# A change to a kernel

A Trainium2 kernel in raw Bass. Each change is traced through the code before it is run; then its result is given, and at the end why.

## The inputs

From the reference program:

~~~python
D_MODEL = 1024
BATCH = 1
SEQ = 512
DEPTH = 1
CHUNK = 64
ATT_HEADS = 8
ATT_KV_HEADS = 2
HEAD_DIM = 64
WINDOW = 128
WIN_CHUNKS = WINDOW // CHUNK
ATT_WIDTH = ATT_HEADS * HEAD_DIM
KV_WIDTH = ATT_KV_HEADS * HEAD_DIM
SSD_INNER = D_MODEL
SSD_HEAD_DIM = 64
SSD_HEADS = SSD_INNER // SSD_HEAD_DIM
SSD_GROUPS = 2
SSD_STATE = 64
CONV_WIDTH = 4
SSD_CONV_DIM = SSD_INNER + 2 * SSD_GROUPS * SSD_STATE
DT_MIN = 0.001
DT_MAX = 0.1
N_EXPERT_GROUPS = 4
EXPERTS_PER_GROUP = 8
N_EXPERTS = N_EXPERT_GROUPS * EXPERTS_PER_GROUP
TOP_K_INNER = 2
D_FF_EXPERT = 256
PLE_DIM = 256
LN_EPS = 1e-5
RMS_EPS = 1e-5
DN_ALPHA = (2 * DEPTH) ** 0.25
DN_BETA = (8 * DEPTH) ** -0.25
NEG_INF = -1e30
IN_PROJ_DIM = ATT_WIDTH + 2 * KV_WIDTH + SSD_INNER + SSD_CONV_DIM + SSD_HEADS + 2 * D_MODEL
kernel_name = 'hybrid_swa_ssd_hmoe_deepnorm'
~~~

The reference program's inputs, by name, type and shape:

~~~text
x: float32 [1, 512, 1024]
p: float32 [1, 1, 512, 256]
ln0_w: float32 [1024]
ln0_b: float32 [1024]
w_in: float32 [1, 1024, 5136]
b_gate: float32 [1, 2, 1024]
conv_w: float32 [1, 4, 1280]
conv_b: float32 [1, 1280]
dt_bias: float32 [1, 16]
a_log: float32 [1, 16]
d_skip: float32 [1, 16]
ssd_norm_w: float32 [1, 1024]
sinks: float32 [1, 8]
w_out_attn: float32 [1, 512, 1024]
w_out_ssd: float32 [1, 1024, 1024]
w_out: float32 [1, 1024, 1024]
ln1_w: float32 [1, 1024]
ln1_b: float32 [1, 1024]
w_router_group: float32 [1, 1024, 4]
b_router_group: float32 [1, 4]
w_router_expert: float32 [1, 1024, 32]
b_router_expert: float32 [1, 32]
w_exp_gate: float32 [1, 4, 8, 1024, 256]
w_exp_up: float32 [1, 4, 8, 1024, 256]
w_exp_down: float32 [1, 4, 8, 256, 1024]
w_ple: float32 [1, 256, 1024]
w_ple_gate: float32 [1, 1024, 1024]
b_ple_gate: float32 [1, 1024]
ln2_w: float32 [1, 1024]
ln2_b: float32 [1, 1024]
~~~

## The kernel

This version passes the check below. Parts that the changes do not touch are left out, as marked.

~~~python
from contextlib import ExitStack
import concourse.bass as bass
from concourse import mybir
ALU = mybir.AluOpType
ACT = mybir.ActivationFunctionType
F32 = mybir.dt.float32
F32R = mybir.dt.float32r
I32 = mybir.dt.int32
U32 = mybir.dt.uint32
AX = mybir.AxisListType
P = 128
D = 1024
S = 512
NT = S // P
KD = D // P
HEADS, HD = 8, 64
SSDH, SP, SN = 16, 64, 64
CONV_W = 4
XBC = 1280
NX = XBC // P
COL_KV, COL_Z, COL_XBC, COL_DT, COL_GATE = 512, 768, 1792, 3072, 3088
NG, NPG, NE, FF = 4, 8, 32, 256
PLE = 256
ALPHA = 2.0 ** 0.25
LN_EPS = 1e-5
RMS_EPS = 1e-5
NEG = -1e30
SLOTS, SLOT = 12, 2048
CAP = 64
EXTRA = 2 * S // CAP - 1
PAIRS = NE // 2
MORE_PAIRS = (EXTRA + 1) // 2
ROWS = (PAIRS + MORE_PAIRS) * 2 * CAP
ZERO_DMAS = (ROWS - NE * CAP) // P // 2
PS = 256
def stream_order(aps):
    w_in = aps["w_in"][0].rearrange("(k p) n -> p k n", p=P)
    def cols(c):
        return [(w_in[:, :, c:c + 256], slice(0, P), "kn", slice(0, 256))]
    out = [cols(COL_XBC + 256 * s) for s in range(5)]
    out += [cols(COL_KV)]
    for s in range(2):
        out.append([(w_in[:, :, 256 * g + 64 * (2 * s + j):][:, :, 0:64], slice(0, P), "kn",
                     slice(128 * j + 64 * g, 128 * j + 64 * g + 64)) for j in range(2) for g in range(2)])
    out += [cols(COL_Z + 256 * s) for s in range(4)]
    def gates(s):
        return [cols(COL_GATE + 256 * s), cols(COL_GATE + D + 256 * s)]
    for s in range(4):
        out += gates(s)
    woa = aps["w_out_attn"][0].rearrange("(g s j d) n -> g s d j n", g=2, s=2, j=2)
    for s in range(2):
        out.append([(woa[g, s], slice(64 * g, 64 * g + 64), "kN", slice(0, D)) for g in range(2)])
    def rows(w, s):
        return [(w[256 * s:256 * s + 256, :].rearrange("(k p) n -> p k n", p=P), slice(0, P), "kN",
                 slice(0, D))]
    out += [rows(aps["w_out_ssd"][0], s) for s in range(4)]
    out += [rows(aps["w_out"][0], s) for s in range(4)]
    assert len(out) == len(SLOT_OF)
    return out
SEQ_XBC, SEQ_KV, SEQ_Q, SEQ_Z, SEQ_WOA, SEQ_WOS, SEQ_WO = (0, 5, 6, 8, 20, 22, 26)
SEQ_GATE = (12, 14, 16, 18)
PROJ = 20
HI_OF = [(4, 5, 8, 9, 10, 11)[seq % 6] if seq < 12 else 4 + seq % 2 for seq in range(PROJ)]
H_SLOT = 6
SLOT_OF = [seq % 4 for seq in range(PROJ)] + [*range(10)]
GATE_SLOT = 8
def uses():
    out = [("pe_xbc", 2 * s + 2) for s in range(5)] + [("pe_kv", 2)] + [("pe_q", 2), ("pe_q", 4)]
    return out + [("pe_z", 2 * s + 2) for s in range(4)] + [("pe_g", 2 * s + 2) for s in range(8)]
USED = uses()
FREED = USED[:PROJ - 4] + [USED[q] for q in (16, 17, 18, 19, 18, 19, 19, 19)] + [("ys_read", 2), ("ys_read", 4)]
MOE_FREED = ([("pe_ya", KD)] * 2 + [("pe_ys", KD)] * 4 + [("pe_mix", 2 * NT)] * 4 + [("ys_read", KD)] * 2)
RING = SLOTS * SLOT
ARENA = 28600
RANKS_AFTER = 2
H1_PARTS = (((2, 3 * NT), (3, 3 * NT)), ((0, 3 * NT + 1),), ((1, 3 * NT + 2),), ())
def gate_of(g):
    return g // 4 * 2 + g % 2, g % 4 // 2
def psum_plan(sems):
    units = []
    def unit(key, banks, *free):
        units.append((key, banks, [(sems[n], v) for n, v in free]))
    for i in range(NT):
# ... lines 84 to 96 left out
    def z(n):
        unit(("z", n), 1, ("z_read", n + 1))
    def sc(n):
        unit(("sc", n), 2, ("sc_read", n + 1))
# ... lines 101 to 110 left out
    def gate():
        g = next(gates)
        unit(("g", g), 1, ("g_read", g + 1))
    def chunk_in(c):
        unit(("xt", c), 2, ("xt_read", c + 1))
        unit(("cb", c), 2, ("cb_act", c + 1), ("cb_dve", c + 1))
# ... lines 117 to 151 left out
    place, holder, at = {}, [[] for _ in range(8)], 0
# ... lines 153 to 156 left out
        need = {}
# ... lines 158 to 168 left out
def block_kernel(nc, aps, out):
    with ExitStack() as ctx:
        def sem(name):
            return ctx.enter_context(nc.semaphore(name))
        with nc.sbuf_tensor("ring_r", [P, RING], F32R) as ring_r, nc.sbuf_tensor("arena_r", [P, ARENA], F32R) as arena_r:
            pass
        ring_words = ctx.enter_context(nc.sbuf_tensor("ring", [P, RING], F32))
        arena = ctx.enter_context(nc.sbuf_tensor("arena", [P, ARENA], F32))
        place = [0]
        def region(n):
            a = place[0]
            place[0] += n
            return a
        def at(base, n, parts=(0, P)):
            if base < RING:
                return ring_words[parts[0]:parts[0] + parts[1], base:base + n]
            return arena[parts[0]:parts[0] + parts[1], base - RING:base - RING + n]
        def shaped(base, pattern, rounded=False, **k):
            n = 1
            for v in k.values():
                n *= v
            if rounded:
                words = ring_r[:, base:base + n] if base < RING else arena_r[:, base - RING:base - RING + n]
            else:
                words = at(base, n)
            return words.rearrange(pattern, **k)
        R_RING = region(SLOTS * SLOT)
        R_T = region(4096)
        R_DT = region(2 * KD * 16)
        R_H, R_Z = region(4096), region(4096)
        R_X = region(5120)
        R_Y = region(2048)
        R_A = region(7168)
# ... lines 202 to 242 left out
        base = shaped(R_H, "p (i n) -> p i n", i=NT, n=D)
# ... lines 244 to 253 left out
        eout = shaped(R_Y, "p (b n) -> p b n", b=2, n=D)
# ... lines 255 to 271 left out
        R_SM = region(192)
# ... lines 273 to 275 left out
        rw = [shaped(R_A + 5120 + NT * NE * j, "p (i n) -> p i n", i=NT, n=NE) for j in range(6)]
        rv = [at(region(NT), NT) for _ in range(12)]
        iota_e = at(region(NE), NE)
        cnt = [at(R_A + 5888 + NE * j, NE) for j in range(6)]
        ctlf = at(region(EXTRA + 2), EXTRA + 2)
        second = shaped(R_A + 5120, "p (i r) -> p i r", i=NT, r=2 * P)
        iota_c = at(R_DT, 2 * P)
        rowf = shaped(region(2 * NT), "p (i c) -> p i c", i=NT, c=2)
        mva = shaped(region(2 * NT), "p (i n) -> p i n", i=NT, n=2)
        sums = shaped(region(4 * NT), "p (i n) -> p i n", i=NT, n=4)
        rowsU = ctx.enter_context(nc.sbuf_tensor("rowsU", [P, 2 * NT], U32))
        ctl = ctx.enter_context(nc.sbuf_tensor("ctl", [P, EXTRA + 2], I32))
        psum = ctx.enter_context(nc.psum_tensor("psum", [P, 8, 512], F32))
        y_dram = nc.dram_tensor("y_rows", [ROWS, D], F32).ap()
        slot_in = [sem(f"slot_in{s}") for s in range(SLOTS)]
        s_aT_mm = sem("aT_mm")
        s_aT_sb = sem("aT_sb")
        s_acs_exp = sem("acs_exp")
        s_act_stats = sem("act_stats")
        s_act_sums = sem("act_sums")
# ... lines 296 to 317 left out
        s_exp_done = sem("exp_done")
        s_fin_ready = sem("fin_ready")
        s_g_read = sem("g_read")
        s_gu_mm = sem("gu_mm")
        s_h1T_read = sem("h1T_read")
        s_h1_ready = sem("h1_ready")
        s_h1_hi = sem("h1_hi")
        s_h1_lo = sem("h1_lo")
        s_iota_c = sem("iota_c")
        s_hT_read = sem("hT_read")
        s_h_ready = sem("h_ready")
        s_kv_read = sem("kv_read")
        s_lmat_exp = sem("lmat_exp")
        s_ln0_in = sem("ln0_in")
        s_ln1_in = sem("ln1_in")
        s_ln2_in = sem("ln2_in")
        s_m_ready = sem("m_ready")
        s_mix_read = sem("mix_read")
        s_mix_ready = sem("mix_ready")
        s_nmax_ready = sem("nmax_ready")
        s_onehot_a = sem("onehot_a")
        s_rowf_moved = sem("rowf_moved")
        s_onehot_ready = sem("onehot_ready")
        s_out_st = sem("out_st")
        s_pT_read = sem("pT_read")
        s_p_in = sem("p_in")
        s_par_in = sem("par_in")
        s_par_read = sem("par_read")
# ... lines 346 to 406 left out
        s_y_act = sem("y_act")
        s_y_dve = sem("y_dve")
# ... lines 409 to 426 left out
        y_st = [sem(f"y_st{b}") for b in range(2)]
        plan, plan_last = psum_plan(sems)
        def bank(key, n=512, banks=1):
            b = plan[key][0]
            flat = psum[:, b:b + banks, :].rearrange("p b n -> p (b n)")
            return flat[:, 0:n]
# ... lines 433 to 439 left out
        def landings(slot, seq):
            return sum(len(loads[q]) for q in range(seq + 1) if SLOT_OF[q] == slot)
        def arrived(eng, seq):
            eng.wait_ge(slot_in[SLOT_OF[seq]], 16 * landings(SLOT_OF[seq], seq))
        def w_parts(seq):
            return ring_parts[:, HI_OF[seq]], ring_parts[:, SLOT_OF[seq]]
        def z_part(n):
            i, c = 2 * (n % 2), 256 * (n // 2)
            return sz[:, i:i + 2, c:c + 256]
        def expert_slot(parity, half, w):
            return 6 * parity + 3 * half + w
        def expert_slot_in(eng, former, parity, half, w):
            s = expert_slot(parity, half, w)
            eng.wait_ge(slot_in[s], former * 16 + 16 * (landings(s, len(loads) - 1) + 1))
        block = ctx.enter_context(nc.Block())
        @block.sync
        def _(sp):
# ... lines 457 to 474 left out
            def gate_slice(s):
                sp.dma_start(pgw[s % 2], w_pg[:, :, PS * s:PS * (s + 1)]).then_inc(pgw_in[s % 2], 16)
# ... lines 477 to 511 left out
            with sp.Fori(0, MORE_PAIRS) as j:
                with sp.If(pairs > j):
                    sp.wait_ge(s_y_mm, j + PAIRS)
                    for half in range(2):
                        e = sp.value_load(ctl[0:1, bass.ds(j * 2 + half, 1)], min_val=0, max_val=NE - 1)
# ... lines 517 to 525 left out
        def _(pool):
            steps = [0]
            def link(ins):
                steps[0] += 1
                ins.then_inc(s_pool_step, 1)
                pool.wait_ge(s_pool_step, steps[0])
            g = nc.gpsimd
            pool.dma_start(ln_w, aps["ln0_w"].rearrange("(a n) -> a n", a=1).broadcast_to([P, D])).then_inc(s_ln0_in, 16)
            pool.dma_start(ln_b, aps["ln0_b"].rearrange("(a n) -> a n", a=1).broadcast_to([P, D])).then_inc(s_ln0_in, 16)
            link(g.memset(ones, 1.0))
            g.affine_select(out=ident, in_=ones, pattern=[[1, P]], compare_op=ALU.is_equal, fill=0.0, base=0,
                            channel_multiplier=-1).then_inc(s_consts, 1)
            g.affine_select(out=upper, in_=ones, pattern=[[1, P]], compare_op=ALU.is_ge, fill=0.0, base=0,
                            channel_multiplier=-1).then_inc(s_consts, 1)
            g.affine_select(out=upstrict, in_=ones, pattern=[[1, P]], compare_op=ALU.is_gt, fill=0.0, base=0,
                            channel_multiplier=-1).then_inc(s_consts, 1)
            g.iota(iota_e, pattern=[[1, NE]], base=0, channel_multiplier=0,
                   allow_small_or_imprecise_dtypes=True).then_inc(s_consts, 1)
            for dst, name in ((dt_bias, "dt_bias"), (a_row, "a_log"), (dskip, "d_skip"), (sink, "sinks"),
                              (rbias[:, 0:NG], "b_router_group"), (rbias[:, NG:36], "b_router_expert")):
                pool.dma_start(dst, aps[name].broadcast_to([P, dst.shape[1]])).then_inc(s_small_in, 16)
            dist, mask = xs[:, 8, 0:256], xs[:, 9, 0:256]
            link(g.iota(dist, pattern=[[-1, 256]], base=P, channel_multiplier=1, allow_small_or_imprecise_dtypes=True))
# ... lines 549 to 552 left out
            zt = shaped(R_Y, "p (r n) -> p r n", r=2, n=D)
            pool.wait_ge(s_dist_in, 1)
            g.memset(zt, 0.0).then_inc(s_zero_set, 1)
            pool.wait_ge(s_zero_set, 1)
            def last_normed(x, w, b, norms):
                pool.wait_ge(s_scaled, norms)
                link(g.tensor_tensor(x, x, w, ALU.mult))
                g.tensor_tensor(x, x, b, ALU.add).then_inc(s_last_normed, 1)
            pool.wait_ge(s_ln0_in, 32)
            last_normed(h[:, NT - 1, :], ln_w, ln_b, 1)
            def rest(seq):
                hi, lo = w_parts(seq)
                pool.wait_ge(s_w_hi, seq + 1)
                g.tensor_tensor(lo, ring[:, SLOT_OF[seq]], hi.bitcast(F32), ALU.subtract).then_inc(s_w_lo, 1)
            for seq in range(2):
                rest(seq)
            zview_y = y_dram[NE * CAP:ROWS].rearrange("(p r) n -> p r n", p=P)
            for r in range(0, zview_y.shape[1], 2):
                pool.dma_start(zview_y[:, r:r + 2, :], zt).then_inc(s_zeroed, 16)
            for seq in range(2, 8):
                rest(seq)
            pool.wait_ge(s_pe_hT, 2 * NT)
            for i in range(NT):
                g.tensor_scalar(h[:, i, :], h[:, i, :], ALPHA, None, ALU.mult).then_inc(s_ah_ready, 1)
            for seq in range(8, PROJ):
                rest(seq)
            pool.wait_ge(s_pe_dt, 1)
            g.iota(iota_c, pattern=[[1, 2 * P]], base=0, channel_multiplier=0,
                   allow_small_or_imprecise_dtypes=True).then_inc(s_iota_c, 1)
            pool.wait_ge(s_pe_yT, NT)
            for dst, name, landed in ((A1w, "ln1_w", s_ln1_in), (A1b, "ln1_b", s_ln1_in), (bple, "b_ple_gate", s_bple_in)):
                pool.dma_start(dst, aps[name].broadcast_to([P, D])).then_inc(landed, 16)
            pool.dma_start(p_in, p_v).then_inc(s_p_in, 16)
            pool.wait_ge(s_h1_ready, NT)
            for dst, name in ((A1w, "ln2_w"), (A1b, "ln2_b")):
                pool.dma_start(dst, aps[name].broadcast_to([P, D])).then_inc(s_ln2_in, 16)
            for i in range(NT):
                g.tensor_scalar(base[:, i, :].rearrange("p (n k) -> p k n", k=KD), h1[:, i], ALPHA, None, ALU.mult)\
                    .then_inc(s_ah1_ready, 1)
            pool.wait_ge(s_rows_ready, 2)
            pool.wait_ge(s_blocks_stored, 1)
            for i in range(NT):
                for c in range(2):
                    g.indirect_dma_start(
                        out=ygat[:, i, c, :], out_offset=None, in_=y_dram,
                        in_offset=bass.IndirectOffsetOnAxis(ap=rowsU[:, 2 * i + c:2 * i + c + 1], axis=0),
                        bounds_check=ROWS - 1, oob_is_err=False).then_inc(y_gath[i], 16)
            pool.wait_ge(s_ln2_in, 32)
            last_normed(base[:, NT - 1, :], A1w, A1b, 2)
        @block.tensor
        def _(pe):
            mm, tr = nc.tensor.matmul, nc.tensor.transpose
            def opened(key, n=512, banks=1):
                for s, v in plan[key][1]:
                    pe.wait_ge(s, v)
                return bank(key, n, banks)
# ... lines 609 to 622 left out
            pe.wait_ge(s_hT_read, 2 * NT)
            def thrice(o, w_hi, w_lo, h_hi, h_lo, first, last, h_stationary=False):
                for j, (a, b) in enumerate(((w_hi, h_hi), (w_hi, h_lo), (w_lo, h_hi)) if not h_stationary else
                                           ((h_hi, w_hi), (h_hi, w_lo), (h_lo, w_hi))):
                    t = mm(o, a, b, start=(first and j == 0), stop=(last and j == 2))
                return t
            def proj(o, seq, columns, signal):
                pe.wait_ge(s_w_lo, seq + 1)
                w_hi, w_lo = w_parts(seq)
                for k in range(KD):
                    t = thrice(o, w_hi[:, k, columns], w_lo[:, k, columns], hT_hi[:, k, :], hT_lo[:, k, :],
                               k == 0, k == KD - 1)
                t.then_inc(signal, 1)
            def proj_tokens(o, seq, columns, i):
                pe.wait_ge(s_w_lo, seq + 1)
                w_hi, w_lo = w_parts(seq)
                ts = slice(i * P, (i + 1) * P)
                for k in range(KD):
                    t = thrice(o, w_hi[:, k, columns], w_lo[:, k, columns], hT_hi[:, k, ts], hT_lo[:, k, ts],
                               k == 0, k == KD - 1, h_stationary=True)
                return t
            def tile_of(n):
                return slice((n % 2) * P, (n % 2 + 1) * P)
# ... lines 646 to 668 left out
            def scores(n):
                i, hf = divmod(n, 2)
                w = 256 if i else P
                if n == 0:
                    pe.wait_ge(s_kv_read, 2)
                    pe.wait_ge(s_q_read, 4)
                o = opened(("sc", n), D, 2).rearrange("p (m w) -> p m w", m=4)
                for m in (0, 2, 1, 3):
                    g = (m // 2) * HD
                    t = mm(o[:, m, 0:w], qT[g:g + HD, 2 * hf + m % 2, i * P:(i + 1) * P],
                           kT[g:g + HD, (i + 1) * P - w:(i + 1) * P], start=True, stop=True)
                t.then_inc(s_pe_sc, 1)
            def zproj(n):
                o = opened(("z", n))
                for j in range(2):
                    t = proj_tokens(o[:, 256 * j:256 * (j + 1)], SEQ_Z + n // 2, slice(0, 256), 2 * (n % 2) + j)
                t.then_inc(s_pe_z, 1)
            def probs_t(n):
                i = n // 2
                kt = 2 if i else 1
                pe.wait_ge(s_prob_ready, n + 1)
                o = opened(("pt", n), D, 2).rearrange("p (m w t) -> p m w t", m=4, w=2)
                for m in range(4):
                    for w in range(kt):
                        t = tr(o[:, m, w, :], prob[:, m, w * P:(w + 1) * P], ident)
                t.then_inc(s_pe_pt, 1)
# ... lines 695 to 708 left out
            def gate():
                g = next(gate_units)
                n, b = gate_of(g)
                proj(opened(("g", g)), SEQ_GATE[n // 2] + b, tile_of(n), s_pe_g)
# ... lines 713 to 723 left out
            def chunk_in(c):
# ... lines 725 to 734 left out
                mm(o[:, 256:272], upper, dta[:, c, :], start=True, stop=True)
                mm(o[:, 272:288], ones, dta[:, c, :], start=True, stop=True).then_inc(s_pe_cb, 1)
            chunk_in(0)
            for c in range(NT):
                ts = slice(c * P, (c + 1) * P)
                def seg(q):
                    o = opened(("seg", c, q))
                    for m in range(4):
                        hh = 4 * q + m
                        t = mm(o[:, m * P:(m + 1) * P], dta[:, c, hh:hh + 1].broadcast_to([P, P]), upper,
                               start=True, stop=True)
                    t.then_inc(s_pe_seg, 1)
# ... lines 747 to 819 left out
            def route(o, i):
                pe.wait_ge(s_wsmall_in, 16 * 3)
                pe.wait_ge(s_h1T_read, i + 1)
                for k in range(KD):
                    t = mm(o[:, 36 * i:36 * i + 36], h1T[:, i, k, :], w_rt[:, k, :], start=(k == 0),
                           stop=(k == KD - 1))
                return t
# ... lines 827 to 860 left out
            def gathered(o, q, k, width):
                for i in range(NT):
                    mm(o, h_hi[i][:, k, :], onehot[q % 2][:, i, 0:width], start=(i == 0), stop=False)
                    t = mm(o, h_lo[:, i, k, :], onehot[q % 2][:, i, 0:width], start=False, stop=(i == NT - 1))
                return t
            def fetch(q, part):
                n = 4 * q + part
                pe.wait_ge(s_xgT_sb, n - 1)
                o = psum[:, 2 + 5 * (part % 2), :].rearrange("p (k t) -> p k t", k=2)
                for k in range(2):
                    t = gathered(o[:, k, :], q, 2 * part + k, 2 * P)
                t.then_inc(s_xT_mm, 1)
            def gate_up(former, parity, buf, columns, copied):
                for half in range(2):
                    expert_slot_in(pe, former, parity, half, 0)
                    expert_slot_in(pe, former, parity, half, 1)
                pe.wait_ge(s_xgT_sb, copied)
                for k in range(KD):
                    for half in range(2):
                        s = expert_slot(parity, half, 0)
                        c = columns + half * CAP
                        t = mm(psum[sides[half], parity, :], xgT[buf][:, k, c:c + CAP], ring[:, s:s + 2, k, :],
                               start=(k == 0), stop=(k == KD - 1))
                t.then_inc(s_gu_mm, 1)
            def down(p, former, parity):
# ... lines 886 to 888 left out
                if not (isinstance(p, int) and p == 0):
                    pe.wait_ge(s_y_act, p)
                    pe.wait_ge(s_y_dve, p)
                for b in range(2):
                    for k in range(2):
# ... lines 894 to 898 left out
            def act_t(p, parity):
                pe.wait_ge(s_eact_sb, p + 1)
                if not (isinstance(p, int) and p == 0):
                    pe.wait_ge(s_aT_sb, p)
                o = psum[:, 3, 0:256].rearrange("p (k t) -> p k t", k=2)
                for k in range(2):
                    t = tr(o[:, k, :], eact[:, parity, k * P:(k + 1) * P], ident)
                t.then_inc(s_aT_mm, 1)
# ... lines 907 to 928 left out
            with pe.Fori(0, MORE_PAIRS) as j:
                with pe.If(pairs > j):
                    pe.wait_ge(s_onehot_ready, j + PAIRS // 2 + 1)
                    for part in range(4):
                        pe.wait_ge(s_xgT_sb, j * 4 + 2 * PAIRS + part - 1)
                        o = psum[:, 2 + 5 * (part % 2), :].rearrange("p (k t) -> p k t", k=2)
                        for k in range(2):
# ... lines 936 to 942 left out
        def _(act):
            A = nc.scalar.activation
            def copy(dst, src):
                return nc.scalar.copy(dst, src)
            sums_made = [0]
            def summed(ins):
                sums_made[0] += 1
                ins.then_inc(s_act_sums, 1)
                act.wait_ge(s_act_sums, sums_made[0])
            def tile_stats(x, i, scratch):
                total, minus_mean, squares = (sums[:, i, j:j + 1] for j in range(3))
                summed(A(scratch, x, ACT.Copy, accum_out=total))
                A(mva[:, i, 0:1], total, ACT.Copy, scale=1.0 / D)
                summed(A(minus_mean, total, ACT.Copy, scale=-1.0 / D))
                summed(A(scratch, x, ACT.Square, bias=minus_mean, accum_out=squares))
                A(mva[:, i, 1:2], squares, ACT.Copy, scale=1.0 / D).then_inc(s_act_stats, 1)
            def scaled(x, norms):
                act.wait_ge(s_roots, norms)
                A(x, x, ACT.Identity, scale=rv[1][:, NT - 1:NT], bias=rv[3][:, NT - 1:NT]).then_inc(s_scaled, 1)
            act.dma_start(par_rows[0:40], aps["conv_w"][0].rearrange("w (n p) -> (w n) p", p=P)).then_inc(s_par_in, 16)
            act.dma_start(par_rows[40:50], aps["conv_b"].rearrange("l (n p) -> (l n) p", p=P)).then_inc(s_par_in, 16)
# ... lines 964 to 968 left out
            def part(seq):
                arrived(act, seq)
                if seq >= 6:
                    name, value = USED[seq - 6 if seq < 14 else seq - 2]
                    act.wait_ge(sems[name], value)
                copy(w_parts(seq)[0], ring[:, SLOT_OF[seq]]).then_inc(s_w_hi, 1)
            part(0)
            part(1)
# ... lines 977 to 982 left out
            act.wait_ge(s_wsmall_in, 16 * 3)
            copy(w_dt_hi, w_dt).then_inc(s_wdt_split, 1)
            for n in range(NX):
                if n % 2:
# ... lines 987 to 993 left out
            act.wait_ge(s_pe_dt, 1)
            copy(dtT, bank("dtT")[0:16]).then_inc(s_dtT_read, 1)
            part(8)
            act.wait_ge(s_pe_kv, 1)
            copy(kT, bank("k")).then_inc(s_kv_read, 1)
            act.wait_ge(s_pe_kv, 2)
            copy(vT, bank("vT")).then_inc(s_kv_read, 1)
            part(9)
            act.wait_ge(s_par_read, 1)
            for j in range(4):
                act.wait_ge(s_pe_q, j + 1)
                copy(qT[:, j, :], bank(("q", j))).then_inc(s_q_read, 1)
                if j % 2:
                    part(10 + j // 2)
# ... lines 1008 to 1012 left out
            act.wait_ge(s_pe_kv, 3)
            copy(vt, bank("v").rearrange("p (i n) -> p i n", i=NT)).then_inc(s_kv_read, 1)
            def z_tanh(n):
                act.wait_ge(s_pe_z, n + 1)
                if n == 0:
                    act.wait_ge(s_silu_done, NX)
                A(z_part(n), bank(("z", n)).rearrange("p (i n) -> p i n", i=2), ACT.Tanh, scale=0.5)\
                    .then_inc(s_tz_done, 1)
                if n in (1, 3):
                    part(12 + n // 2)
            def softmax_exp(n):
                w = 256 if n >= 2 else P
                act.wait_ge(s_nmax_ready, n + 1)
                a = att[:, n % 2]
                for m in range(4):
                    A(prob[:, m, 0:w], prob[:, m, 0:w], ACT.Exp, bias=a[:, 1, m:m + 1],
                      accum_out=a[:, 3, m:m + 1])
                A(a[:, 2, :], a[:, 2, :], ACT.Exp).then_inc(s_exp_done, 1)
            def probs_out(n):
                act.wait_ge(s_pe_pt, n + 1)
                if n:
                    act.wait_ge(s_pe_av, n)
                w = 2 if n >= 2 else 1
                copy(probT[:, :, 0:w, :], bank(("pt", n), D, 2).rearrange("p (m w t) -> p m w t", m=4, w=2)[:, :, 0:w, :])\
                    .then_inc(s_pt_read, 1)
            def attn_out(n):
                i, hf = divmod(n, 2)
                act.wait_ge(s_pe_av, n + 1)
                if n == 0:
                    act.wait_ge(s_zeroed, 16 * ZERO_DMAS)
                copy(yaT[:, 2 * hf:2 * hf + 2, i * P:(i + 1) * P], bank(("av", n), 256).rearrange("p (j t) -> p j t", j=2))\
                    .then_inc(s_av_read, 1)
# ... lines 1045 to 1051 left out
            def gate_tanh(g):
                n, b = gate_of(g)
                act.wait_ge(s_pe_g, g + 1)
                if g == 0:
                    act.wait_ge(s_pe_z, 8)
                A(gact[:, n, b, :], bank(("g", g)), ACT.Tanh, scale=0.5,
                  bias=b_gate[:, 8 * b + n:8 * b + n + 1]).then_inc(s_g_read, 1)
                if g % 2 and 14 + g // 2 < PROJ:
                    part(14 + g // 2)
            for c in range(NT):
                act.wait_ge(s_pe_xt, c + 1)
                if c:
                    act.wait_ge(s_y_ready, c)
                copy(xtok, bank(("xt", c), D, 2)).then_inc(s_xt_read, 1)
                act.wait_ge(s_cb_dve, c + 1)
                if c:
# ... lines 1068 to 1079 left out
            for kk in range(2):
                act.wait_ge(s_pe_pT, kk + 1)
                copy(pT[:, kk, :], bank(("pT", kk))).then_inc(s_pT_read, 1)
            for i in range(NT):
                act.wait_ge(s_pe_h1T, i + 1)
# ... lines 1085 to 1087 left out
            A(lg[:, :, 0:NG], lg[:, :, 0:NG], ACT.Exp)
            A(rv[4], rv[4], ACT.Exp).then_inc(s_rt_exp, 1)
            for n in range(4 * NT):
                for i, read in H1_PARTS[n - 3 * NT] if n >= 3 * NT else ():
                    act.wait_ge(s_pe_pl, read)
                    copy(h_hi[i], h1[:, i]).then_inc(s_h1_hi, 1)
                act.wait_ge(s_pg_read, n + 1)
                A(pgt[:, n % 4, :], pgt[:, n % 4, :], ACT.Tanh, scale=0.5).then_inc(s_pg_tanh, 1)
            def rows_copy(n, buf, part, src, width):
                act.wait_ge(s_xT_mm, n + 1)
                copy(xgT[buf][:, 2 * part:2 * part + 2, 0:width], src.rearrange("p (k t) -> p k t", k=2)[:, :, 0:width])\
                    .then_inc(s_xgT_sb, 1)
            def hidden_tanh(p, u):
                act.wait_ge(s_gu_mm, p + 1)
                A(eth[:, u % 2, :], psum[:, u % 2, 0:FF], ACT.Tanh, scale=0.5).then_inc(s_tanh_sb, 1)
            def act_copy(p, u):
                act.wait_ge(s_aT_mm, p + 1)
                copy(eactT[:, u % 2], psum[:, 3, 0:256].rearrange("p (k t) -> p k t", k=2)).then_inc(s_aT_sb, 1)
            def out_copy(p, stores, u):
                act.wait_ge(s_y_mm, p + 1)
                if not (isinstance(stores, int) and stores == 0):
                    act.wait_ge(y_st[u % 2], stores)
                copy(eout[:, u % 2, 0:512], psum[:, 4, :]).then_inc(s_y_act, 1)
                act.wait_ge(s_y_act, p + 1)
                act.wait_ge(s_y_dve, p + 1)
                act.dma_start(y_dram[bass.ds(p * 2 * CAP, 2 * CAP)], eout[:, u % 2, :]).then_inc(y_st[u % 2], 16)
            act.wait_ge(s_pe_mix, 2 * NT)
            for part in range(4):
                rows_copy(part, 0, part, bank(("xf", part)), 2 * P)
            for p in range(PAIRS):
                q = p // 2
                hidden_tanh(p, p % 2)
                more = q < PAIRS // 2 - 1
                part = 2 * (p % 2)
                if more:
# ... lines 1123 to 1126 left out
                out_copy(p, 16 * q, p % 2)
            pairs = act.value_load(ctl[0:1, EXTRA + 1:EXTRA + 2], min_val=0, max_val=MORE_PAIRS)
            with act.Fori(0, MORE_PAIRS) as j:
                with act.If(pairs > j):
                    p = j + PAIRS
                    for part in range(4):
                        rows_copy(j * 4 + 2 * PAIRS + part, 0, part, psum[:, 2 + 5 * (part % 2), :], P)
                    hidden_tanh(p, 0)
                    act_copy(p, 0)
                    out_copy(p, j * 16 + 16 * (PAIRS // 2), 0)
                act.nop()
            act.wait_ge(y_st[0], pairs * 16 + 16 * (PAIRS // 2))
            act.wait_ge(y_st[1], 16 * (PAIRS // 2))
            copy(att[0:1, 0, 5, 0:1], att[0:1, 0, 4, 0:1]).then_inc(s_blocks_stored, 1)
            for i in range(NT - 1):
                act.wait_ge(s_combined, 2 * i + 2)
                tile_stats(base[:, i, :], i, h1_words[:, i, :])
            scaled(base[:, NT - 1, :], 2)
            for i in (0, 1, 3, 2):
                if i < NT - 1:
                    act.wait_ge(s_fin_ready, i + 1)
                else:
                    act.wait_ge(s_last_normed, 2)
                act.dma_start(out_v[i], base[:, i, :]).then_inc(s_out_st, 16)
            act.wait_ge(s_out_st, 16 * NT)
        @block.vector
        def _(dve):
            v = nc.vector
            steps, counts = [0], {}
            def link(ins):
                steps[0] += 1
                ins.then_inc(s_dve_step, 1)
                dve.wait_ge(s_dve_step, steps[0])
            def seen(s):
                counts[s.name] = counts.get(s.name, 0) + 1
                return counts[s.name]
            def rsqrt(dst, src, t):
                link(v.tensor_scalar(dst.bitcast(I32), src.bitcast(I32), -0.5, float(0x5F3759DF), ALU.mult, ALU.add))
                for _ in range(3):
                    link(v.tensor_tensor(t, dst, dst, ALU.mult))
                    link(v.scalar_tensor_tensor(t, t, -0.5, src, ALU.mult, ALU.mult))
                    link(v.scalar_tensor_tensor(dst, t, 1.5, dst, ALU.add, ALU.mult))
            def normed(x, w, b, out, signal):
                for s in range(2):
                    link(v.bn_stats(stats[:, 6 * s:6 * s + 6], x[:, 512 * s:512 * s + 512]))
                link(v.bn_aggr(mv[:, 0:2], stats))
                link(v.tensor_scalar(mv[:, 2:3], mv[:, 1:2], LN_EPS, None, ALU.add))
                rsqrt(mv[:, 3:4], mv[:, 2:3], mv[:, 4:5])
                link(v.scalar_tensor_tensor(x, x, mv[:, 0:1], w, ALU.subtract, ALU.mult))
                by_k = lambda t: t.rearrange("p (n k) -> p k n", k=KD)
                v.scalar_tensor_tensor(out, by_k(x), mv[:, 3:4], by_k(b), ALU.mult, ALU.add).then_inc(signal, 1)
                dve.wait_ge(signal, seen(signal))
            def tile_stats(x, i):
                for s in range(2):
                    link(v.bn_stats(stats[:, 6 * s:6 * s + 6], x[:, 512 * s:512 * s + 512]))
                link(v.bn_aggr(mva[:, i, :], stats))
            def tiles_normed(x, w, b, signal, then=lambda i: None):
                link(v.tensor_scalar(rv[0], mva[:, :, 1], LN_EPS, None, ALU.add))
                rsqrt(rv[1], rv[0], rv[2])
                v.scalar_tensor_tensor(rv[3], mva[:, :, 0], -1.0, rv[1], ALU.mult, ALU.mult).then_inc(s_roots, 1)
                for i in range(NT - 1):
                    link(v.scalar_tensor_tensor(x[:, i, :], x[:, i, :], mva[:, i, 0:1], w, ALU.subtract, ALU.mult))
                    v.scalar_tensor_tensor(x[:, i, :], x[:, i, :], rv[1][:, i:i + 1], b, ALU.mult, ALU.add)\
                        .then_inc(signal, 1)
                    dve.wait_ge(signal, seen(signal))
                    then(i)
            def h_rest(i):
                for b in range(2):
                    dve.wait_ge(s_hT_hi, 2 * i + b + 1)
                    o = (slice(None), slice(4 * b, 4 * b + 4), slice(i * P, (i + 1) * P))
                    v.tensor_tensor(hT_lo[o], bank(("hT", i, b)).rearrange("p (k t) -> p k t", k=4),
                                    hT_hi[o].bitcast(F32), ALU.subtract).then_inc(s_hT_read, 1)
# ... lines 1199 to 1219 left out
            def conv(n):
# ... lines 1221 to 1223 left out
                for w in (2, 1, 0):
# ... lines 1225 to 1229 left out
                    else:
                        ins.then_inc(s_conv_read, 1)
                        dve.wait_ge(s_conv_read, n + 1)
            def silu(n):
                dve.wait_ge(s_ctanh_done, n + 1)
                v.scalar_tensor_tensor(xs[:, n, :], ctanh[:, n % 2, :], 1.0, xs[:, n, :], ALU.add, ALU.mult)\
                    .then_inc(s_silu_done, 1)
                dve.wait_ge(s_silu_done, seen(s_silu_done))
# ... lines 1238 to 1288 left out
            def softmax_out(n):
                w = 256 if n >= 2 else P
                a = att[:, n % 2]
                pr = prob[:, :, 0:w]
                dve.wait_ge(s_exp_done, n + 1)
                link(v.tensor_tensor(a[:, 4, :], a[:, 2, :], a[:, 3, :], ALU.add))
                link(v.reciprocal(a[:, 5, :], a[:, 4, :]))
                v.tensor_tensor(pr, pr, a[:, 5, :].unsqueeze(2).broadcast_to([P, 4, w]), ALU.mult)\
                    .then_inc(s_prob_ready, 1)
                dve.wait_ge(s_prob_ready, seen(s_prob_ready))
            def silu_z(n):
                dve.wait_ge(s_tz_done, n + 1)
                v.scalar_tensor_tensor(z_part(n), z_part(n), 1.0, bank(("z", n)).rearrange("p (i n) -> p i n", i=2),
                                       ALU.add, ALU.mult).then_inc(s_z_read, 1)
                dve.wait_ge(s_z_read, seen(s_z_read))
# ... lines 1304 to 1309 left out
            def out_t(c):
                dve.wait_ge(s_pe_yT, c + 1)
                v.tensor_tensor(yT[:, c], bank(("yT", c), D, 2).rearrange("p (k t) -> p k t", k=KD),
                                     norm_w.unsqueeze(2).broadcast_to([P, KD, P]), ALU.mult)\
                    .then_inc(s_yT_read, 1)
                dve.wait_ge(s_yT_read, seen(s_yT_read))
            for c in range(NT):
# ... lines 1317 to 1332 left out
                def seg(q):
                    dve.wait_ge(s_pe_seg, 4 * c + q + 1)
                    if 4 * c + q >= 2:
                        dve.wait_ge(s_pe_yd, 4 * c + q - 1)
                    for m in range(4):
                        ins = v.tensor_scalar(lmat[:, q % 2, m, :], bank(("seg", c, q))[:, m * P:(m + 1) * P],
                                              acs[:, 0, 4 * q + m:4 * q + m + 1], 0.0, ALU.subtract, ALU.min)
                    ins.then_inc(s_seg_read, 1)
                    dve.wait_ge(s_seg_read, 4 * c + q + 1)
                def decayed(q):
                    dve.wait_ge(s_lmat_exp, 4 * c + q + 1)
                    v.tensor_tensor(lmat[:, q % 2], lmat[:, q % 2],
                                         cbm[:, q // 2, :].unsqueeze(1).broadcast_to([P, 4, P]), ALU.mult)\
                        .then_inc(s_m_ready, 1)
                    dve.wait_ge(s_m_ready, seen(s_m_ready))
# ... lines 1348 to 1438 left out
            def first_max(vals, n, top, index, onehot):
                link(v.tensor_reduce(top, vals, AX.X, ALU.max))
                link(v.tensor_tensor(t5[:, :, 0:n], vals, along(top, n), ALU.is_equal))
                link(v.scalar_tensor_tensor(t5[:, :, 0:n], t5[:, :, 0:n], -64.0, iotas(n), ALU.mult, ALU.add))
                link(v.tensor_reduce(index, t5[:, :, 0:n], AX.X, ALU.min))
                link(v.tensor_scalar(index, index, 64.0, None, ALU.add))
                link(v.tensor_tensor(onehot, iotas(n), along(index, n), ALU.is_equal))
# ... lines 1446 to 1468 left out
            def ple_sum(n):
                s = n // NT
                dve.wait_ge(s_pe_pl, n + 1)
                v.tensor_tensor(pgt[:, n % 4, :], bank(("pl", n))[:, 0:PS], bple[:, PS * s:PS * (s + 1)], ALU.add)\
                    .then_inc(s_pg_read, 1)
                dve.wait_ge(s_pg_read, seen(s_pg_read))
            def ple_out(n):
                s, i = divmod(n, NT)
                dve.wait_ge(s_pg_tanh, n + 1)
                v.scalar_tensor_tensor(pgt[:, n % 4, :], pgt[:, n % 4, :], 1.0, bank(("pl", n))[:, PS:2 * PS], ALU.add,
                                       ALU.mult).then_inc(s_pp_read, 1)
                dve.wait_ge(s_pp_read, seen(s_pp_read))
                dve.wait_ge(s_ah1_ready, i + 1)
                hs = slice(PS * s, PS * (s + 1))
                v.scalar_tensor_tensor(base[:, i, hs], pgt[:, n % 4, :], 0.5, base[:, i, hs], ALU.mult, ALU.add)\
                    .then_inc(s_base_ready, 1)
                dve.wait_ge(s_base_ready, seen(s_base_ready))
            dve.wait_ge(s_bple_in, 16)
            for n in range(RANKS_AFTER + 1):
                ple_sum(n)
            dve.wait_ge(s_pe_rk, 1)
            rk = bank("rk", 160)
            rank, count = t4, cnt[0]
            link(v.tensor_copy(rank, rk[:, 0:128].rearrange("p (i n) -> p i n", i=NT)))
            v.tensor_copy(count, rk[:, 128:160])\
                .then_inc(s_rk_read, 1)
            dve.wait_ge(s_rk_read, seen(s_rk_read))
            more, csum = cnt[1], [cnt[2], cnt[3]]
            link(v.tensor_scalar(more, count, float(CAP), None, ALU.is_gt))
            for b in range(2, S // CAP):
                link(v.scalar_tensor_tensor(more, count, float(CAP * b), more, ALU.is_gt, ALU.add))
            link(v.tensor_copy(csum[0], more))
            a = 0
            for d in (1, 2, 4, 8, 16):
                link(v.tensor_copy(csum[1 - a][:, 0:d], csum[a][:, 0:d]))
                link(v.tensor_tensor(csum[1 - a][:, d:NE], csum[a][:, d:NE], csum[a][:, 0:NE - d], ALU.add))
                a = 1 - a
            csum = csum[a]
# ... lines 1507 to 1533 left out
            def tokens_rows(q, buf, fetched, rebased, moved):
                if fetched is not None:
                    dve.wait_ge(s_xT_mm, fetched)
                if rebased is not None:
                    dve.wait_ge(s_rowf_moved, rebased)
                    dve.wait_ge(s_onehot_ready, q)
                o = onehot[buf]
                v.tensor_tensor(o, columns, rows_of(0), ALU.is_equal).then_inc(s_onehot_a, 1)
                v.tensor_tensor(second, columns, rows_of(1), ALU.is_equal).then_inc(s_onehot_a, 1)
                dve.wait_ge(s_onehot_a, q * 2 + 2)
                v.tensor_tensor(o, o.bitcast(F32), second, ALU.add).then_inc(s_onehot_ready, 1)
                v.tensor_scalar(rowf, rowf, -float(moved), None, ALU.add).then_inc(s_rowf_moved, 1)
            def h1_rest(i):
                dve.wait_ge(s_h1_hi, [i for part in H1_PARTS for i, read in part].index(i) + 1)
                v.tensor_tensor(h_lo[:, i], h1[:, i], h_hi[i].bitcast(F32), ALU.subtract).then_inc(s_h1_lo, 1)
            dve.wait_ge(s_iota_c, 1)
            tokens_rows(0, 0, None, None, 4 * CAP)
            for n in range(4 * NT):
                if RANKS_AFTER < n:
                    ple_sum(n)
                if n >= RANKS_AFTER:
                    ple_out(n - RANKS_AFTER)
                for i, read in H1_PARTS[n - 3 * NT] if n >= 3 * NT else ():
                    h1_rest(i)
            for n in range(4 * NT - RANKS_AFTER, 4 * NT):
                ple_out(n)
            dve.wait_ge(s_pe_pl, 4 * NT)
            tokens_rows(1, 1, None, 1, 4 * CAP)
            def hidden(p, u):
                dve.wait_ge(s_tanh_sb, p + 1)
                hg, hu = psum[:, u % 2, 0:FF], psum[:, u % 2, FF:2 * FF]
                by_k = lambda t: t.rearrange("p (n k) -> p n k", k=2)
                e = eact_wide[:, u % 2]
                v.scalar_tensor_tensor(e, by_k(eth[:, u % 2, :]), 1.0, by_k(hg), ALU.add, ALU.mult).then_inc(s_eact_a, 1)
                dve.wait_ge(s_eact_a, p + 1)
                v.tensor_tensor(e, e, by_k(hu), ALU.mult).then_inc(s_eact_sb, 1)
            def out_half(p, stores, u):
                dve.wait_ge(s_y_mm, p + 1)
                if not (isinstance(stores, int) and stores == 0):
                    dve.wait_ge(y_st[u % 2], stores)
                v.tensor_copy(eout[:, u % 2, 512:1024], psum[:, 5, :]).then_inc(s_y_dve, 1)
            for p in range(PAIRS):
                q = p // 2
                hidden(p, p % 2)
                if p % 2 == 0 and q + 2 < PAIRS // 2:
                    tokens_rows(q + 2, q % 2, 4 * q + 4, q + 2, 4 * CAP)
                out_half(p, 16 * q, p % 2)
            pairs = dve.value_load(ctl[0:1, EXTRA + 1:EXTRA + 2], min_val=0, max_val=MORE_PAIRS)
            with dve.Fori(0, MORE_PAIRS) as j:
                with dve.If(pairs > j):
                    tokens_rows(j + PAIRS // 2, 0, j * 4 + 2 * PAIRS, j + PAIRS // 2, 2 * CAP)
                    hidden(j + PAIRS, 0)
                    out_half(j + PAIRS, j * 16 + 16 * (PAIRS // 2), 0)
                dve.nop()
            for i in range(NT):
                dve.wait_ge(y_gath[i], 32)
                x = base[:, i, :]
                for c in range(2):
                    v.scalar_tensor_tensor(x, ygat[:, i, c, :], rv[8 + c][:, i:i + 1], x, ALU.mult, ALU.add)\
                        .then_inc(s_combined, 1)
                    dve.wait_ge(s_combined, 2 * i + c + 1)
                if i == NT - 1:
# ... lines 1596 to 1599 left out
_INS = ["x", "p", "ln0_w", "ln0_b", "w_in", "b_gate", "conv_w", "conv_b", "dt_bias", "a_log", "d_skip", "ssd_norm_w",
# ... lines 1601 to 1603 left out
def kernel(**inputs):
# ... lines 1605 to 1610 left out
    for name in _INS:
        a = _np.ascontiguousarray(inputs[name])
        arrays[f"in_{name}_dram"] = a
        aps[name] = nc.dram_tensor(f"in_{name}_dram", a.shape, _mybir.dt.from_np(a.dtype), kind="ExternalInput").ap()
    out = nc.dram_tensor("out_0_dram", (1, S, D), F32, kind="ExternalOutput").ap()
# ... lines 1616 to 1619 left out
~~~

## The check

Each version is built for the chip and then run in the instruction-level simulator with its race detector on. The run must end, and the outputs must be finite and agree with the reference within bounds. A version can fail by a data race, a semaphore race, a deadlock, NaN or inf, wrong values, a read of memory that it has not written, or a refusal by the build. The simulator fills memory that was never written with NaN and refuses most reads of bytes that still belong to an earlier tile. The race detector takes semaphore waits and drains, with what follows from them, as order. Queue order serves between TensorE's matmuls and transposes, except in the row-tile case below; on another engine it does not order a compute instruction's write after an earlier compute instruction's read, whatever the distance. It also counts as data races, when nothing orders them, two engines on one PSUM bank and 32-partition quadrant, reads included; two matmuls from different row tiles of one tiling mode into one bank and quadrant; and two Pool instructions in which different Q7 cores both read or both write the same 16 partitions, the cores being counted from each operand's start partition. A wait on an engine's compute instruction covers its earlier compute instructions. Most reads of SBUF or PSUM bytes last written under another tensor's name are refused, padding included.

## Change 1, to the kernel above

~~~diff
--- before.py
+++ after.py
@@ -283,6 +283,10 @@
         rowf = shaped(region(2 * NT), "p (i c) -> p i c", i=NT, c=2)
         mva = shaped(region(2 * NT), "p (i n) -> p i n", i=NT, n=2)
         sums = shaped(region(4 * NT), "p (i n) -> p i n", i=NT, n=4)
+        row_id = at(region(PAIRS), PAIRS)
+        row_of = at(region(2), 2)
+        store_f = at(region(PAIRS), PAIRS)
+        storeU = ctx.enter_context(nc.sbuf_tensor("storeU", [P, PAIRS], U32))
         rowsU = ctx.enter_context(nc.sbuf_tensor("rowsU", [P, 2 * NT], U32))
         ctl = ctx.enter_context(nc.sbuf_tensor("ctl", [P, EXTRA + 2], I32))
         psum = ctx.enter_context(nc.psum_tensor("psum", [P, 8, 512], F32))
@@ -324,6 +328,7 @@
         s_h1_hi = sem("h1_hi")
         s_h1_lo = sem("h1_lo")
         s_iota_c = sem("iota_c")
+        s_store_ready = sem("store_ready")
         s_hT_read = sem("hT_read")
         s_h_ready = sem("h_ready")
         s_kv_read = sem("kv_read")
@@ -579,6 +584,10 @@
             pool.wait_ge(s_pe_dt, 1)
             g.iota(iota_c, pattern=[[1, 2 * P]], base=0, channel_multiplier=0,
                    allow_small_or_imprecise_dtypes=True).then_inc(s_iota_c, 1)
+            g.iota(row_id, pattern=[[2 * CAP, PAIRS]], base=0, channel_multiplier=1,
+                   allow_small_or_imprecise_dtypes=True).then_inc(s_iota_c, 1)
+            g.iota(row_of, pattern=[[-CAP, 2]], base=0, channel_multiplier=1,
+                   allow_small_or_imprecise_dtypes=True).then_inc(s_iota_c, 1)
             pool.wait_ge(s_pe_yT, NT)
             for dst, name, landed in ((A1w, "ln1_w", s_ln1_in), (A1b, "ln1_b", s_ln1_in), (bple, "b_ple_gate", s_bple_in)):
                 pool.dma_start(dst, aps[name].broadcast_to([P, D])).then_inc(landed, 16)
@@ -589,6 +598,13 @@
             for i in range(NT):
                 g.tensor_scalar(base[:, i, :].rearrange("p (n k) -> p k n", k=KD), h1[:, i], ALPHA, None, ALU.mult)\
                     .then_inc(s_ah1_ready, 1)
+            pool.wait_ge(s_store_ready, 1)
+            for p in range(PAIRS):
+                pool.wait_ge(s_y_act, p + 1)
+                pool.wait_ge(s_y_dve, p + 1)
+                g.indirect_dma_start(
+                    out=y_dram, out_offset=bass.IndirectOffsetOnAxis(ap=storeU[:, p:p + 1], axis=0), in_=eout[:, p % 2, :],
+                    in_offset=None, bounds_check=ROWS - 1, oob_is_err=False).then_inc(y_st[p % 2], 16)
             pool.wait_ge(s_rows_ready, 2)
             pool.wait_ge(s_blocks_stored, 1)
             for i in range(NT):
@@ -1108,9 +1124,6 @@
                 if not (isinstance(stores, int) and stores == 0):
                     act.wait_ge(y_st[u % 2], stores)
                 copy(eout[:, u % 2, 0:512], psum[:, 4, :]).then_inc(s_y_act, 1)
-                act.wait_ge(s_y_act, p + 1)
-                act.wait_ge(s_y_dve, p + 1)
-                act.dma_start(y_dram[bass.ds(p * 2 * CAP, 2 * CAP)], eout[:, u % 2, :]).then_inc(y_st[u % 2], 16)
             act.wait_ge(s_pe_mix, 2 * NT)
             for part in range(4):
                 rows_copy(part, 0, part, bank(("xf", part)), 2 * P)
@@ -1134,6 +1147,9 @@
                     hidden_tanh(p, 0)
                     act_copy(p, 0)
                     out_copy(p, j * 16 + 16 * (PAIRS // 2), 0)
+                    act.wait_ge(s_y_act, p + 1)
+                    act.wait_ge(s_y_dve, p + 1)
+                    act.dma_start(y_dram[bass.ds(p * 2 * CAP, 2 * CAP)], eout[:, 0, :]).then_inc(y_st[0], 16)
                 act.nop()
             act.wait_ge(y_st[0], pairs * 16 + 16 * (PAIRS // 2))
             act.wait_ge(y_st[1], 16 * (PAIRS // 2))
@@ -1493,6 +1509,12 @@
             v.tensor_copy(count, rk[:, 128:160])\
                 .then_inc(s_rk_read, 1)
             dve.wait_ge(s_rk_read, seen(s_rk_read))
+            dve.wait_ge(s_iota_c, 3)
+            for half in range(2):
+                q = slice(half * CAP, (half + 1) * CAP)
+                ins = v.tensor_tensor(store_f[q], count[q, half:NE:2], row_of[q, half:half + 1].broadcast_to([CAP, PAIRS]),
+                                      ALU.is_gt)
+                link(ins)
             more, csum = cnt[1], [cnt[2], cnt[3]]
             link(v.tensor_scalar(more, count, float(CAP), None, ALU.is_gt))
             for b in range(2, S // CAP):
@@ -1546,7 +1568,6 @@
             def h1_rest(i):
                 dve.wait_ge(s_h1_hi, [i for part in H1_PARTS for i, read in part].index(i) + 1)
                 v.tensor_tensor(h_lo[:, i], h1[:, i], h_hi[i].bitcast(F32), ALU.subtract).then_inc(s_h1_lo, 1)
-            dve.wait_ge(s_iota_c, 1)
             tokens_rows(0, 0, None, None, 4 * CAP)
             for n in range(4 * NT):
                 if RANKS_AFTER < n:
@@ -1557,6 +1578,9 @@
                     h1_rest(i)
             for n in range(4 * NT - RANKS_AFTER, 4 * NT):
                 ple_out(n)
+            link(v.tensor_scalar(store_f, store_f, -float(4 * ROWS), float(4 * ROWS), ALU.mult, ALU.add))
+            link(v.tensor_tensor(store_f, store_f, row_id, ALU.add))
+            v.tensor_copy(storeU[:, :], store_f).then_inc(s_store_ready, 1)
             dve.wait_ge(s_pe_pl, 4 * NT)
             tokens_rows(1, 1, None, 1, 4 * CAP)
             def hidden(p, u):
~~~

### Trace

1. The hunks, in order.
   - New regions: `row_id` (16 words), `row_of` (2), `store_f` (16). New tensor `storeU`, [128, 16] U32.
   - New semaphore `s_store_ready`.
   - Two Pool iotas follow `iota_c`; `s_iota_c` now reaches 3.
   - Pool waits for `s_store_ready`, then issues 16 indirect stores of `eout[:, p % 2]` into `y_dram`, incrementing `y_st[p % 2]`.
   - `out_copy` on ScalarE loses two waits and its DMA; the dynamic loop gets them back, with buffer 0.
   - VectorE waits `s_iota_c` >= 3 and builds `store_f` from `count`.
   - The later wait on `s_iota_c` goes.
   - VectorE builds `storeU` after the last `ple_out`.

2. Space. `ring` and `arena` take (24576 + 28600) * 4 = 212704 bytes per partition. `rowsU` is 32 bytes, `ctl` 68 (96 padded to 32), `storeU` 64: 212896 in all. The Trainium skill's SBUF page gives about 208 KiB usable, 212992 bytes, so 96 remain. Inside the arena, the printed regions are 4096 + 256 + 4096 + 4096 + 5120 + 2048 + 7168 = 26880, then 192 + 48 + 32 + 17 + 8 + 8 + 16 = 321, then 34 new: 27235 of 28600. Lines 202 to 275 hold regions not shown, so neither total can be formed completely; nothing printed overflows.

3. Iota values. `row_id` = 128p + partition: p = 0 gives 0..127, p = 7 gives 896..1023, p = 15 gives 1920..2047. `row_of` = partition - 64*half. Only partitions 0..63 are used with half 0 and 64..127 with half 1, so each reads 0..63. These are the only writers, both before the third increment.

4. Does the wait for 3 stall? Pool reaches the iotas after `s_pe_dt` and the `rest` loops, before `s_pe_yT`. VectorE meets the wait after `s_pe_rk`, far later. Nothing in the Pool path to the iotas needs the router. The removed wait for 1 is covered by the wait for 3 earlier on the same VectorE stream, before `tokens_rows(0, ...)`.

5. Operands of `store_f`. `count` is `cnt[0]`, at R_A + 5888. The first pass reads partitions 0..63, columns 0, 2, ..., 30; the second reads partitions 64..127, columns 1, 3, ..., 31. That is expert 2p + half for pair p. Both SBUF inputs start in one quadrant (0, then 64), so the differing-quadrant hang is not entered. `count` is complete: `s_rk_read` is waited. `second` covers R_A + 5120 to 6143 and overwrites `cnt[0]` later. Is `store_f` read from there? No, it has its own region and both writes are linked first.

6. Index arithmetic. ROWS = (16 + 8) * 128 = 3072, and 4 * ROWS = 12288. Flag 1 gives 0 + row_id, at most 2047; flag 0 gives 12288 + row_id, above `bounds_check` 3071. All are exact in fp32. The two link lines order `store_f`, and the U32 copy increments `s_store_ready`. Every partition and column of `storeU` is written before Pool passes its wait for 1. In one store, 128 partitions carry distinct valid rows, so the repeated-index hazard of the DMA page does not arise.

7. Does Pool deadlock? Before `s_store_ready`, Pool has issued the four `s_ah1_ready` multiplies which VectorE needs in `ple_out`. VectorE then signals. Trip p = 0 needs `s_y_act` 1 and `s_y_dve` 1; neither copy waits on a store for q = 0. p = 2 needs 3, whose copies wait `y_st[0]` >= 16, supplied by trip 0. p = 15 needs 16, whose copies wait `y_st[1]` >= 112, given by p = 1..13. Each store depends only on earlier stores. `s_rows_ready` and `s_blocks_stored` come after in Pool and do not feed the experts in any printed line; the experts function is partly left out.

8. Buffer reuse. Pool reads `eout[:, 0]` at p = 0 after both halves are signalled. ScalarE and VectorE rewrite it at p = 2 only after `y_st[0]` >= 16. Trips 0 and 1 use different semaphores, and the next increment of each semaphore depends on the full earlier one, so partial counts cannot mix.

9. Could Pool and ScalarE increments on `y_st[0]` mix? Pool's last on it is p = 14, reaching 128. In the dynamic loop, j = 0 `out_copy` waits 128 before its copy, and only then comes the ScalarE DMA. At j = 1 it waits 144. The final wait is 128 + 16 * pairs; `y_st[1]` ends at 128 for p = 15. No wait is met by two candidate increments.

10. Removed waits. ScalarE no longer waits `s_y_dve` in static pairs. Does anything lean on it? PE still waits both signals before banks 4 and 5 are rewritten. `hidden_tanh(p + 2)` reuses `eth`; `out_copy(p)` waited `s_y_mm`, which follows `act_t(p)` and its `s_eact_sb` p + 1, so VectorE had read `eth`. That edge needs no `s_y_dve`.

11. DRAM writes. Zeroing covers rows 2048..3071; valid static stores cover 0..2047; dynamic stores start at p = 16, row 2048. ScalarE waited `s_zeroed` in `attn_out`, and its later `s_y_act` carries this to Pool. Stores 0 and 1 may be in flight together, on rows 0..127 and 128..255: disjoint. If indirect destinations counted as the whole of `y_dram`, they would overlap unordered; the Trainium skill does not say how the check counts them.

12. DRAM reads. Rows with rank >= count are now never written, for example rows 5..63 of an expert with five tokens. The gather names rows through `rowsU`, one per token choice. A choice with rank below 64 has rank < count, so its flag is 1 and its row is stored; higher ranks go to extra blocks, stored whole. The lines that form `rowsU` are partly left out. The gather names `in_=y_dram` as a whole, and the retained zeroing of rows 2048.. suggests that unwritten rows may have mattered; by indices alone they are not read.

13. Completion. The gather waits `s_blocks_stored`, which follows both full `y_st` totals, so every store has landed.

14. Forecast. No certain fault appears in the printed lines. The riskiest access is the gather over a `y_dram` with unwritten rows, closed for used rows by `count > row_of` in the `ALU.is_gt` line. Remaining risks are a whole-tensor view of the gather, then of the scatters, then hidden space. A pass is somewhat more likely than not.

Verdict before the run: it passes the check (chance of passing: 60 in 100).

### Result

The version was refused by the build.

~~~text
AssertionError: ran out of SBUF while allocating tensor ctl (dt.int32[128, 17]); need 68B, have 32B (base=229312, top=229344)
  line 1640, in kernel: block_kernel(nc, aps, out)
  line 291, in block_kernel: ctl = ctx.enter_context(nc.sbuf_tensor("ctl", [P, EXTRA + 2], I32))
~~~

## Trying a fix

The message says that `ctl` needs 68 bytes per partition and has 32: base 229312, top 229344. It names `ctl`, but `ctl` is unchanged. The line the change adds before it, `storeU = ctx.enter_context(...)`, takes PAIRS = 16 words, 64 bytes. Without it the base would be 229248, leaving 96 bytes, enough for 68 or its padded 96. Step 2 counted 212800 bytes before `ctl`; the base stands 16512 higher, which is 16384 and 128 more, likely scratch and left-out allocations. A repair can give the integer indices a place without a new allocation. Shrinking `ARENA` would rest on left-out regions. `store_f` has the same shape and word size, and nothing reads its floats after the final conversion, so that conversion can write in place.

~~~diff
--- before.py
+++ after.py
@@ -287,5 +287,5 @@
         row_of = at(region(2), 2)
         store_f = at(region(PAIRS), PAIRS)
-        storeU = ctx.enter_context(nc.sbuf_tensor("storeU", [P, PAIRS], U32))
+        storeU = store_f.bitcast(U32)
         rowsU = ctx.enter_context(nc.sbuf_tensor("rowsU", [P, 2 * NT], U32))
         ctl = ctx.enter_context(nc.sbuf_tensor("ctl", [P, EXTRA + 2], I32))
~~~

The base before `ctl` falls back to 229248, as in the passing kernel. The conversion reads and writes identical four-byte elements, follows a linked addition, and signals `s_store_ready` before Pool reads them. An offset operand viewed through `bitcast` is new here. The larger risk is what the allocation failure hid: scatters counted as writes of all of `y_dram`, which would overlap unordered, or the gather refused over rows that masked stores leave unwritten. Chance of passing: 50 in 100.

The patched version passed the check.

The run confirms that removing the `storeU` allocation cures the shortage and that the indirect stores accept offsets seen through `bitcast`; the patched version was not run on a chip. The floats of `store_f` are given up, with no overlap lost. Neither risk named in the forecast, whole-tensor scatters or unwritten gather rows, stopped the check. That 128 bytes go likely to left-out allocations was a guess. `ARENA` could be trimmed instead, if its left-out regions leave room.

## Why change 1 failed

The rule is the allocator's: every `nc.sbuf_tensor` that is still open takes its own bytes per partition below a fixed top, and the build refuses the first one that does not fit, whichever line used up the room. The message states that limit; the Trainium skill's SBUF page gives the usable size as about 208 KiB. Before the change the slack left after `rowsU` held `ctl`. No ordering or value was in question.

On a chip. The build refuses this version, so no program exists and nothing reaches a chip.

The trace in hindsight. Step 2 visited the right place and passed it. It took "about 208 KiB" as exactly 212992 bytes and read the 96 left as room, closing with "nothing printed overflows". The top in the message is 32 below 224 KiB (229376), and the base held 128 bytes beyond the skill page's 16 KiB reserve and the four printed tensors `ring`, `arena`, `rowsU` and `storeU`. The printed names do not identify those bytes, and the step's "212896 in all" left them out. The 32 bytes alone would have left 64 of the 96 spare; the 128 unnamed bytes made the shortage.

Step 2's own figures showed the thin margin: 64 bytes of growth and 96 claimed spare, against an approximate limit and with lines left out. Step 2 conceded that neither total could be formed completely, yet step 14 ranked "hidden space" last. The arena sum, 27235 of 28600, concerns only what fits inside `arena`, which was not the limit that failed.

The first run stopped before any data-flow step was exercised. The patched version passed, so the whole-tensor views feared in steps 11, 12 and 14 caused no refusal.

To carry over. When a change adds an `nc.sbuf_tensor` to a kernel whose fixed-size tensors already nearly fill SBUF, treat a computed margin of some tens of bytes as no margin, because the skill page's usable size is approximate and bytes that no line at hand names count too. Buffers carved from an existing arena must be counted separately from new allocations beside it.
